# A change to a kernel

A Trainium2 kernel in raw Bass. Each change is traced through the code before it is run; then its result is given, and at the end why.

## The inputs

From the reference program:

~~~python
D_MODEL = 1024
BATCH = 1
SEQ = 256
DEPTH = 2
DEC_BATCH = 8
DEC_SEQ = 4
PAST_LEN = 2048
PAGE_SIZE = 128
N_AB_LAYERS = (DEPTH + 1) // 2
N_C_LAYERS = DEPTH // 2
H_A = 8
N_A = 64
C_A = H_A * N_A
W_LORA = 64
A_LORA = 64
G_LORA = 128
A_SHIFT_COLS = 3 * C_A + W_LORA + A_LORA + G_LORA
RWKV_GN_EPS = 64e-5
H_B = 4
DK_B = 128
DV_B = 128
C_B = H_B * DV_B
RET_CHUNK = 128
ROPE_THETA = 10000.0
RET_GN_EPS = 1e-5
AB_COLS = A_SHIFT_COLS + 2 * H_B * DK_B + 2 * C_B
H_C = 8
DK_C = 128
DV_C = 128
C_C = H_C * DV_C
CONV_W = 4
GDN_CHUNK = 64
N_QKV_C = 2 * H_C * DK_C + C_C
C_COLS = N_QKV_C + 2 * H_C + C_C
D_FF = 2816
LN_EPS = 1e-5
DEEPNORM_ALPHA = (2 * DEPTH) ** 0.25
DEEPNORM_BETA = (8 * DEPTH) ** -0.25
kernel_name = 'rwkv7_retnet_gdn_macaron_deepnorm_step'
~~~

## The kernel

This version passes the check below. Parts that the changes do not touch are left out, as marked.

~~~python
from contextlib import ExitStack
import numpy as np
import concourse.bass as bass
from concourse import mybir
F32 = mybir.dt.float32
F32R = mybir.dt.float32r
ALU = mybir.AluOpType
ACT = mybir.ActivationFunctionType
P = 128
D = 1024
DT = D // P
SEQ, DB, DS = 256, 8, 4
NS = DB * DS
T = SEQ + NS
F = 2816
FT = F // P
ALPHA = 4.0 ** 0.25
LN_EPS = 1e-5
RWKV_EPS = 64e-5
RET_EPS = 1e-5
# ... lines 21 to 33 left out
for _f, _m in ((0, None), (None, "ab"), (1, None), (2, None), (None, "gdn"), (3, None)):
    if _f is not None:
        STAGES += [(f"up{_f}", "up", 2 * FT), (f"down{_f}", "down", 2 * DT)]
    elif _m == "ab":
        STAGES += [("za", "za", ZA), ("zb", "zb", ZB), ("abo", "abo", DT)]
# ... lines 39 to 45 stand in the diff
def layout_constants():
    s = np.arange(P)[:, None]
    t = np.arange(P)[None, :]
# ... lines 49 to 52 left out
    allc["mean"] = np.full((P, P), 1.0 / D)
# ... lines 54 to 67 left out
    first = np.zeros(T, bool)
# ... lines 69 to 73 left out
    allc["eps"] = np.tile(np.array([LN_EPS, 4 * LN_EPS, RWKV_EPS, RET_EPS, 1e-6, 1.0])[None], (P, 1))
# ... lines 75 to 98 left out
    for group in (allc, ab, gd):
# ... lines 100 to 105 left out
        arrays.append(np.ascontiguousarray(np.concatenate(parts, 1)))
# ... lines 107 to 109 left out
PCOLS = {}
_at = 0
for _n, _w in (("ln_g", 48), ("ln_b", 48), ("mu", ZA), ("w0", 4), ("a0", 4), ("kk", 4), ("ka", 4), ("rk", 4),
               ("gng", 4), ("gnb", 4), ("rgg", 4), ("rgb", 4), ("conv", 4 * QKV), ("ng", 1), ("alog", 1),
               ("dtb", 1)):
# ... lines 115 to 126 stand in the diff
            for name in ("Y", "X" if l < LEVELS - 1 else "XT"):
                jobs.extend((name, tag, j, c, l) for j in range(2) for c in range(2))
    norm(0)
    jobs.extend((k, t) for k in ("lora_w", "lora_a", "gate") for t in range(4))
    jobs.extend(("l2", t) for t in range(4))
    jobs.extend(("bonus", t) for t in range(4))
    jobs.extend(("nat", j, m) for m in NAT_ORDER for j in range(3))
    jobs.extend(("gram", j, e, q) for j in range(2) for q in range(2) for e in range(2))
    jobs.extend(("MV", j, c) for j in range(2) for c in range(2))
# ... lines 136 to 138 left out
        jobs.extend((k, j, c) for k in ("OH", "QG") for c in range(2))
# ... lines 140 to 144 left out
    jobs.extend((k, t) for k in ("gnm", "gnv") for t in range(4))
# ... lines 146 to 179 left out
def bank_of(key):
    return JOBS[key] % JOB_BANKS
# ... lines 182 to 185 left out
    for name, kind, n in STAGES:
# ... lines 187 to 192 left out
TABLE, UNITS, _ = stage_table()
# ... lines 194 to 207 left out
PHASES = ["ffn0", "norm0", "ab0", "norm1", "ffn1", "norm2", "ffn2", "norm3", "gdn0", "norm4", "ffn3", "norm5"]
PHASE_STAGES = {ph: ([f"up{ph[3]}", f"down{ph[3]}"] if ph[:3] == "ffn" else []) for ph in PHASES}
PHASE_STAGES["ab0"] = ["za", "zb", "abo"]
# ... lines 211 to 216 stand in the diff
MIX_NAMES = {"blk", "id64", "rot", "cos", "sin", "rdec", "rdec4", "zeta", "zeta4", "xi", "xi4", "sel8"}
M_COLS = 25728
A_Z, A_KT, A_BATCH = 0, 0, 1152
# ... lines 220 to 228 left out
def delta_kernel(nc, a):
    ctx = ExitStack()
    with ctx:
        def sb(name, cols, dt=F32):
            return ctx.enter_context(nc.sbuf_tensor(name, [P] + list(cols), dt))
        _sems = {}
        def sem(name):
            if name not in _sems:
                _sems[name] = ctx.enter_context(nc.semaphore(name))
            return _sems[name]
        raw = [sb(f"raw{i}", [UW2]) for i in range(RAW)]
        whi = [sb(f"whi{i}", [UW2], F32R) for i in range(SPL)]
        wlo = [sb(f"wlo{i}", [UW2], F32R) for i in range(SPL)]
        x = sb("x", [DT, T])
        with ExitStack() as region:
            xhi_all = region.enter_context(nc.sbuf_tensor("xhi", [P, DT, TX], F32R))
            xlo_all = region.enter_context(nc.sbuf_tensor("xlo", [P, DT, TX], F32R))
# ... lines 246 to 251 stand in the diff
        cst = sb("cst", [CONST_ALL.shape[1]])
        mixc = sb("mixc", [3240])
        par = sb("par", [NPAR])
        with ExitStack() as region:
            hhi = region.enter_context(nc.sbuf_tensor("hhi", [P, FT, T], F32R))
            hlo = region.enter_context(nc.sbuf_tensor("hlo", [P, FT, T], F32R))
            sg = region.enter_context(nc.sbuf_tensor("sg", [P, 2, TX], F32))
            hb = region.enter_context(nc.sbuf_tensor("hb", [P, 2, T], F32))
            ub = region.enter_context(nc.sbuf_tensor("ub", [P, 2, TX], F32))
        M = ctx.enter_context(nc.sbuf_tensor("M", [P, M_COLS], F32))
        r3 = r[:].rearrange("p (d t) -> p d t", d=DT)
        kr = r[:].rearrange("p (t x s) -> p t x s", t=4, x=2)
        gemm = [ctx.enter_context(nc.psum_tensor(f"gemm{i}", [P, 512], F32)) for i in range(4)]
        jobb = [ctx.enter_context(nc.psum_tensor(f"job{i}", [P, 512], F32)) for i in range(JOB_BANKS)]
# ... lines 266 to 268 left out
        bank_free = [sem(f"bank_free{i}") for i in range(4)]
        filled = [sem(f"filled{i}") for i in range(JOB_BANKS)]
        drained = [sem(f"drained{i}") for i in range(JOB_BANKS)]
        x_hi, x_lo = sem("x_hi"), [sem("x_lo_even"), sem("x_lo_odd")]
        hid_hi, hid_lo = sem("hid_hi"), sem("hid_lo")
        def C(name, rows=slice(0, P)):
            at, w = CAT[name]
            src = mixc if name in MIX_NAMES else cst
            return src[rows, at:at + w]
        def pc(name, i=0, rows=slice(0, P)):
            at, _ = PCOLS[name]
            return par[rows, at + i:at + i + 1]
# ... lines 281 to 288 left out
        def full(key):
            return filled[bank_of(key)], uses_before(key) + 1
        def empty(key):
            return drained[bank_of(key)], uses_before(key)
        def out(key):
            return drained[bank_of(key)], uses_before(key) + 1
        def stage_read(eng, stage):
            kind, n, u0, use = TABLE[stage]
            for b in range(4):
                mine = sum(1 for k in range(n) if k % 4 == b and (kind != "down" or k % 2 == 0))
                if mine:
                    eng.wait_ge(bank_free[b], use[b] + mine)
# ... lines 301 to 303 left out
        def low_parts(eng, ops, version, first, src):
            for d in range(first, DT, 2):
                eng.wait_ge(x_hi, DT * version + d + 1)
                ops.tensor_tensor(xlo[:, d, :], src(d), xhi[:, d, :].bitcast(F32), ALU.subtract
                                  ).then_inc(x_lo[first], 1)
        def bc(ap, dim, n):
            v = ap.unsqueeze(dim)
            shape = list(v.shape)
            shape[dim] = n
            return v.to_broadcast(shape)
        def units(eng, n, body, peel=False, loop=True):
            loops = max((n - 2) // 4, 0) if loop else 0
            first = 1 if peel and loops else 0
# ... lines 317 to 371 left out
        def ab_tensor(pe, env):
            start, stage = env["start"], env["stage"]
            def fin(ins, key):
                ins.then_inc(filled[bank_of(key)], 1)
# ... lines 376 to 380 left out
            def behind(k):
                if k == 4:
                    pe.wait_ge(sem("const_in"), 64)
                    pe.wait_ge(sem("lora_act"), 1)
                    lora("lora_w", slice(0, 64), 12, 0)
                elif k == 5:
                    lora("lora_a", slice(64, P), 12, 0)
                elif k == 6:
                    pe.wait_ge(sem("lora_act"), 2)
                    lora("gate", slice(0, P), 13, 512)
                elif k == 7:
                    pe.wait_ge(sem("ksq"), 1)
                    for t in range(4):
                        bank = start(("l2", t))
                        fin(pe.matmul(bank[:, 0:T], C("blk"), a_tb[:, t, :], start=True, stop=True), ("l2", t))
# ... lines 396 to 726 left out
        def ab_scalar(act, env):
# ... lines 728 to 732 left out
            def rows_in(i, j, u0, use):
# ... lines 734 to 746 left out
                elif k in (4, 5, 6):
                    name, dst, bias = (("lora_w", a_ld, "w0"), ("lora_a", a_a, "a0"), ("gate", a_gate, None))[k - 4]
# ... lines 749 to 876 left out
        def ab_vector(dve, env):
# ... lines 878 to 1004 left out
            for e in range(2):
# ... lines 1006 to 1009 left out
                for xx in range(2):
                    ins = V.tensor_tensor(o[:, :, xx, :], src[:, :, xx, :], mask4("up4", 64, NROW), ALU.mult)
# ... lines 1012 to 1106 left out
            for h in range(4):
                ins = V.scalar_tensor_tensor(out=b_s[:, 1, h, :], in0=b_s[:, 0, h, :], scalar=GAMMA[h] ** P,
# ... lines 1109 to 1165 left out
        def ab_pool(pool, env):
# ... lines 1167 to 1234 left out
            for h in range(4):
                ins = G.tensor_tensor(b_vb[:, h, :, :], bc(b_vn[NROW, 2, h, :], 1, DB), bc(C("selb", NROW), 2, P),
# ... lines 1237 to 1300 left out
        def gdn_tensor(pe, env):
            start, stage = env["start"], env["stage"]
# ... lines 1303 to 1542 left out
        def gdn_scalar(act, env):
# ... lines 1544 to 1546 left out
            def done(ins, key):
# ... lines 1548 to 1561 left out
            def conv_in(k0, behind):
                def consume(i, j, u0, use):
                    k = i * 4 + (k0 + j)
                    act.wait_ge(unit_done, i * 4 + (u0 + j + 1))
                    nc.scalar.activation(g_raw[:, k, 3:3 + SEQ], gemm[j][:, 0:SEQ], ACT.Copy)
                    nc.scalar.activation(g_raw[:, k, 3 + SEQ:PADW].rearrange("p (b s) -> p b s", s=7)[:, :, 3:7],
                                         gemm[j][:, SEQ:T].rearrange("p (b s) -> p b s", s=DS), ACT.Copy
                                         ).then_inc(bank_free[j], 1)
                    if k0 or not isinstance(i, int) or i or j:
                        conv_out(i * 4 + (k0 + j - 1), (j - 1) % 2)
                    if behind and isinstance(i, int):
                        behind(4 * i + j)
# ... lines 1574 to 1613 left out
            def logs(n):
# ... lines 1615 to 1617 left out
                done(nc.scalar.activation(dst, jb(key, w).rearrange("p (h t) -> p h t", h=HC), ACT.Ln,
                                          bias=C("eps")[:, 4:5], scale=1.0 / P), key)
# ... lines 1620 to 1624 left out
            nc.scalar.activation(rows_e, rows_e, ACT.Ln, bias=C("eps", R32)[:, 5:6]).then_inc(sem("soft"), 1)
# ... lines 1626 to 1644 left out
            for l in range(1, LEVELS):
# ... lines 1646 to 1657 left out
                elif l == 4:
                    key = ("dsvk", 0)
                    act.wait_ge(*full(key))
                    for n, (dst, col) in enumerate(((q_xv, 0), (q_kd, 2))):
                        for g in range(2):
                            at = (2 * n + g) * P
                            ins = nc.scalar.activation(dst[:, g, :], jb(key)[:, at:at + P], ACT.Copy,
                                                       scale=q_tok[:, col, g:g + 1])
# ... lines 1666 to 1713 left out
        def gdn_vector(dve, env):
# ... lines 1715 to 1722 left out
            def conv(k0, behind):
                def consume(i, j, u0, use):
# ... lines 1725 to 1727 left out
                    for q in range(4):
# ... lines 1729 to 1732 left out
                        else:
                            dve.wait_ge(sem("conv"), k * 4 + q)
                            ins = V.scalar_tensor_tensor(out=g_acc[:, j % 2, :], in0=src, scalar=cw,
# ... lines 1736 to 1957 left out
        def gdn_pool(pool, env):
# ... lines 1959 to 2024 left out
            for h in range(4):
                G.tensor_tensor(g_s0[h], g_s0[h], bc(g_egc[:, h, 4:12], 2, P), ALU.mult).then_inc(sem("s0_scaled"), 1)
# ... lines 2027 to 2059 left out
        phases = PHASES
        @block.sync
        def _(sp):
# ... lines 2063 to 2079 left out
            for q in range(2):
                sp.wait_ge(sem("x_new"), DT * (n - len(LATE_SCALE)) + 4 * q + 4)
                sp.dma_start(a["y"][:, 4 * q:4 * q + 4, :], x[:, 4 * q:4 * q + 4, :]).then_inc(sem("y_stored"), 16)
            sp.wait_ge(sem("y_stored"), 32)
        def width(unit):
            return UW2 if FIRST_UNIT[unit][1] == "down" else UW1
# ... lines 2086 to 2095 left out
        def second_unit(n):
            u = TABLE[NORM_STAGE[n]][2] + TABLE[NORM_STAGE[n]][1] + 1
            return u if u < last_unit() else None
        def split_hi(act, i, c, w):
            act.wait_ge(raw_in[c % RAW], (i + (c // 4 + 1)) * 16)
            if c >= SPL:
                act.wait_ge(unit_done, i * 4 + (c - SPL + 1))
            nc.scalar.activation(whi[c % SPL][:, 0:w], raw[c % RAW][:, 0:w], ACT.Copy).then_inc(hi_ready, 1)
        def split_lo(dve, i, c, w):
            dve.wait_ge(hi_ready, i * 4 + (c + 1))
            nc.vector.tensor_tensor(wlo[c % SPL][:, 0:w], raw[c % RAW][:, 0:w],
                                    whi[c % SPL][:, 0:w].bitcast(F32), ALU.subtract).then_inc(lo_ready, 1)
        @block.tensor
        def _(pe):
            at = [0]
            def start(key):
                assert JOBS[key] == at[0], (key, at[0])
                at[0] += 1
                wait_count(pe, *empty(key))
                return jobb[bank_of(key)]
            def stage(name, version, behind=None, late=None):
# ... lines 2117 to 2123 stand in the diff
                    s = (u0 + j) % SPL
                    if kind == "down":
                        bank, parts, f0 = gemm[j - j % 2], 11, 11 * (j % 2)
                        hi, lo = hhi, hlo
                    else:
                        bank, parts, f0 = gemm[j], 8, 0
                        hi, lo = xhi_all, xlo_all
                    first_unit = isinstance(i, int) and i == 0 and j == 0
                    if first_unit and late is not None:
                        pe.wait_ge(sem("bias_hi"), k_)
                        pe.wait_ge(sem("bias_lo"), k_)
                    if kind == "down" and isinstance(i, int) and i == 0 and j < 2:
                        pe.wait_ge(hid_lo, FT * version + 11 * (j + 1))
                    if kind != "down" or j % 2 == 0:
                        wait_count(pe, bank_free[j], i + use[j])
                    for q in range(parts):
# ... lines 2140 to 2145 stand in the diff
                        pe.matmul(bank[:, 0:w_], wlo[s][:, w], hi[:, f0 + q, 0:w_], start=False, stop=False)
# ... lines 2147 to 2154 stand in the diff
                    mm.then_inc(unit_done, 1)
                    if behind:
                        behind(4 * i + j)
                units(pe, n, body, peel=True, loop=kind not in WRITTEN_OUT)
            def keep_warm(n, count=WARM):
                if f"norm{n}" == phases[-1]:
                    return
                names = [name for name, _, _ in STAGES]
                bank_use = TABLE[names[names.index(NORM_STAGE[n]) + 1]][3][0]
# ... lines 2164 to 2192 stand in the diff
                    ab_tensor(pe, env)
                elif kind == "gdn":
                    gdn_tensor(pe, env)
        @block.scalar
        def _(act):
            chain = [0]
            def link(ins):
                chain[0] += 1
                ins.then_inc(sem("act_chain"), 1)
                act.wait_ge(sem("act_chain"), chain[0])
            def stage(name, consume):
                kind, n, u0, use = TABLE[name]
                def body(i, j):
                    w = next_width(u0, kind, i, j)
                    if kind not in SPLIT_FIRST:
                        consume(i, j, u0, use)
                    if w and not left_to_norm(name, i, j):
                        split_hi(act, i, u0 + j + 2, w)
                    if kind in SPLIT_FIRST:
                        consume(i, j, u0, use)
                units(act, n, body, peel=u0 == 0 or kind in SPLIT_FIRST, loop=kind not in WRITTEN_OUT)
            def silu(i, j, u0, use):
                if j % 2 == 0:
                    act.wait_ge(unit_done, i * 4 + (u0 + j + 1))
                    if j == 0 or j == 2:
                        wait_count(act, bank_free[j + 1], i + use[j + 1])
                    nc.scalar.activation(sg[:, j // 2, 0:T], gemm[j][:, 0:T], ACT.Silu).then_inc(bank_free[j], 1)
            def late_stage(name, k):
                kind, n, u0, use = TABLE[name]
                def body(i, j):
# ... lines 2223 to 2229 stand in the diff
            def idle(i, j, u0, use):
# ... lines 2231 to 2265 stand in the diff
                    if f"norm{n}" != phases[-1]:
                        nc.scalar.activation(xhi[:, d, :], r3[:, d, :], ACT.Identity, bias=b).then_inc(x_hi, 1)
                    else:
                        nc.scalar.activation(x[:, d, :], r3[:, d, :], ACT.Identity, bias=b).then_inc(sem("x_new"), 1)
                if f"norm{n}" != phases[-1]:
                    for d in range(DT):
                        nc.scalar.activation(x[:, d, :], r3[:, d, :], ACT.Identity, bias=pc("ln_b", n * DT + d)
# ... lines 2273 to 2275 left out
            for q in range(2):
                split_hi(act, 0, q, UW1)
                act.wait_ge(sem(f"x_in{q}"), 16)
                for d in range(4 * q, 4 * q + 4):
                    nc.scalar.activation(xhi[:, d, :], x[:, d, :], ACT.Copy).then_inc(x_hi, 1)
            act.wait_ge(sem("scratch_set"), 1)
            env = dict(link=link, stage=stage, idle=idle)
            for ph in phases:
                kind, n = ph[:-1], int(ph[-1])
                if kind == "ffn":
                    preload(ACT.Silu)
                    if n == 0:
# ... lines 2288 to 2294 stand in the diff
                    ab_scalar(act, env)
                elif kind == "gdn":
                    gdn_scalar(act, env)
        @block.vector
        def _(dve):
            chain = [0]
            def link(ins):
                chain[0] += 1
                ins.then_inc(sem("dve_chain"), 1)
                dve.wait_ge(sem("dve_chain"), chain[0])
            def stage(name, consume):
                kind, n, u0, use = TABLE[name]
                def body(i, j):
                    w = next_width(u0, kind, i, j)
                    if kind not in SPLIT_FIRST:
                        consume(i, j, u0, use)
                    if w and not left_to_norm(name, i, j):
                        split_lo(dve, i, u0 + j + 2, w)
                    if kind in SPLIT_FIRST:
                        consume(i, j, u0, use)
                units(dve, n, body, peel=u0 == 0 or kind in SPLIT_FIRST, loop=kind not in WRITTEN_OUT)
            def gated(ffn):
                def consume(i, j, u0, use):
                    if j % 2 == 1:
                        h = j // 2
                        dve.wait_ge(unit_done, i * 4 + (u0 + j + 1))
                        dve.wait_ge(bank_free[j - 1], i + (use[j - 1] + 1))
                        wait_count(dve, hid_lo, i * 2 + FT * ffn)
                        nc.vector.tensor_tensor(hb[:, h, :], sg[:, h, 0:T], gemm[j][:, 0:T],
                                                ALU.mult).then_inc(bank_free[j], 1)
                return consume
# ... lines 2326 to 2349 stand in the diff
                            return
                        bank, d = j - 1, i * 2 + j // 2
                        if late is not None:
                            dve.wait_ge(sem("x_late"), d + (DT * late + 1))
                    else:
                        bank, d = j, i * 4 + j
                    dve.wait_ge(unit_done, i * 4 + (u0 + j + 1))
# ... lines 2357 to 2380 stand in the diff
                                                  ALU.subtract)
                    if d < DT - 1:
# ... lines 2383 to 2412 stand in the diff
                for d in (4 * q, 4 * q + 2):
                    dve.wait_ge(x_hi, d + 1)
                    nc.vector.tensor_tensor(xlo[:, d, :], x[:, d, :], xhi[:, d, :].bitcast(F32), ALU.subtract
                                            ).then_inc(x_lo[0], 1)
            env = dict(link=link, stage=stage, residual=residual)
            for ph in phases:
                kind, n = ph[:-1], int(ph[-1])
                if kind == "ffn":
                    if n == 0:
# ... lines 2422 to 2428 stand in the diff
                    ab_vector(dve, env)
                elif kind == "gdn":
                    gdn_vector(dve, env)
        @block.gpsimd
        def _(pool):
            nc.gpsimd.memset(act_scratch[:], 1.0).then_inc(sem("scratch_set"), 1)
            nc.gpsimd.memset(rstd[:], 1.0).then_inc(sem("scale_set"), 1)
            chain = [0]
            def link(ins):
                chain[0] += 1
                ins.then_inc(sem("pool_chain"), 1)
# ... lines 2440 to 2445 stand in the diff
                    if d == 0:
                        continue
                    ins = nc.gpsimd.tensor_tensor(xsum[:], r3[:, 0, :] if d == 1 else xsum[:], r3[:, d, :], ALU.add)
                    if d < DT - 2:
                        link(ins)
                ins.then_inc(sem("summed"), 1)
            def split_hidden(ffn):
                use = TABLE[f"up{ffn}"][3]
                def tile(i, h):
                    f = i * 2 + h
                    if ffn == 0:
                        pool.wait_ge(bank_free[2 * h + 1], i + (use[2 * h + 1] + 1))
# ... lines 2458 to 2461 left out
                    nc.gpsimd.tensor_tensor(hlo[:, f, :], hb[:, h, :], hhi[:, f, :].bitcast(F32),
                                            ALU.subtract).then_inc(hid_lo, 1)
                with pool.Fori(0, FT // 2) as i:
                    tile(i, 0)
                    tile(i, 1)
            def late_x(ffn):
# ... lines 2468 to 2473 stand in the diff
            low_parts(pool, nc.gpsimd, 0, 1, lambda d: x[:, d, :])
            pool.dma_start(cst[:], a["const"]).then_inc(sem("const_in"), 16)
            pool.dma_start(mixc[:, 0:CONST_AB.shape[1]], a["const_ab"]).then_inc(sem("const_in"), 16)
            pool.dma_start(par[:], a["par"]).then_inc(sem("const_in"), 16)
            pool.dma_start(g2w2, a["lora"]).then_inc(sem("const_in"), 16)
            for ph in phases:
# ... lines 2480 to 2505 left out
def lay_out(i):
# ... lines 2507 to 2510 left out
    for name, kind, n in STAGES:
# ... lines 2512 to 2539 left out
    par = np.zeros((P, NPAR), f)
# ... lines 2541 to 2543 left out
    put("ln_g", _tiles(i["ln_g"].reshape(-1)))
    put("ln_b", _tiles(i["ln_b"].reshape(-1)))
    for name, key in (("mu", "rwkv_mu"), ("w0", "rwkv_w0"), ("a0", "rwkv_a0"), ("kk", "rwkv_k_k"), ("ka", "rwkv_k_a"),
                      ("rk", "rwkv_r_k"), ("gng", "rwkv_gn_g"), ("gnb", "rwkv_gn_b"), ("rgg", "ret_gn_g"),
                      ("rgb", "ret_gn_b")):
# ... lines 2549 to 2590 left out
~~~

## The check

Each version is built for the chip and then run in the instruction-level simulator with its race detector on. The run must end, and the outputs must be finite and agree with the reference within bounds. A version can fail by a data race, a semaphore race, a deadlock, NaN or inf, wrong values, a read of memory that it has not written, or a refusal by the build. The simulator fills memory that was never written with NaN and refuses most reads of bytes that still belong to an earlier tile.

## Change 1, to the kernel above

~~~diff
--- before.py
+++ after.py
@@ -39,7 +39,7 @@
     else:
         STAGES += [("ba", "ba", 1), ("qk", "conv", 16), ("v", "conv", 8), ("zg", "gate", 8), ("gdo", "out", DT)]
 SPLIT_FIRST = ("conv", "gate", "za", "zb")
-WRITTEN_OUT = ("za", "zb", "abo")
+WRITTEN_OUT = ("za", "zb", "abo", "down")
 WARM = 16
 ZA_ORDER = [12, 13, 4, 5, 6, 7, 0, 1, 2, 3, 8, 9, 10, 11]
 ZPW = 1 + SEQ + DB * 5
@@ -115,12 +115,14 @@
     PCOLS[_n] = (_at, _w)
     _at += _w
 NPAR = _at
-LN_B = PCOLS["ln_b"][0]
+LN_B, LN_G = PCOLS["ln_b"][0], PCOLS["ln_g"][0]
 JOB_BANKS = 4
 NAT_ORDER = (0, 3, 1, 2)
 def plan_jobs():
     jobs = []
     def norm(n):
+        if n in (0, 2, 3, 5):
+            jobs.append(("first", n))
         jobs.extend([("mean", n), ("var", n)])
     def invert(tag):
         for l in range(1, LEVELS):
@@ -211,6 +213,9 @@
 PHASE_STAGES["gdn0"] = ["ba", "qk", "v", "zg", "gdo"]
 NORM_STAGE = {0: "down0", 1: "abo", 2: "down1", 3: "down2", 4: "gdo", 5: "down3"}
 LATE_SCALE = {1: 1, 2: 2, 4: 3}
+LATE_OF = {f: n for n, f in LATE_SCALE.items()}
+EARLY = {0: 0, 2: 1, 3: 2, 5: 3}
+BOTH = 2
 TX = T + 2
 X_VERSION = {0: 1, 1: 3, 2: 4, 3: 5, 4: 7}
 FFN_VERSION = {0: 0, 1: 3, 2: 4, 3: 7}
@@ -246,6 +251,8 @@
         xhi, xlo = xhi_all[:, :, 0:T], xlo_all[:, :, 0:T]
         s0_space = sb("s0_space", [2 * DT * TX])
         rstd = sb("rstd", [TX])
+        first_mean = sb("first_mean", [T])
+        rest_mean = sb("rest_mean", [T])
         xsum = sb("xsum", [T])
         act_scratch = sb("act_scratch", [2])
         r = sb("r", [DT * T])
@@ -2117,7 +2124,8 @@
                 kind, n, u0, use = TABLE[name]
                 w_ = T if late is None else TX
                 if late is not None:
-                    var_bank = start(("var", late))
+                    if late != BOTH:
+                        var_bank = start(("var", late))
                     k_ = sorted(LATE_SCALE).index(late) + 1
                 def body(i, j):
                     pe.wait_ge(lo_ready, i * 4 + (u0 + j + 1))
@@ -2140,6 +2148,8 @@
                         w = slice(q * P, (q + 1) * P)
                         first = q == 0 and f0 == 0
                         last = q == parts - 1 and (kind != "down" or j % 2 == 1)
+                        if first_unit and late == BOTH and q == DT - 1:
+                            rest(late)
                         if first_unit and kind != "down":
                             pe.wait_ge(x_hi, DT * version + q + 1)
                         pe.matmul(bank[:, 0:w_], whi[s][:, w], hi[:, f0 + q, 0:w_], start=first, stop=False)
@@ -2147,8 +2157,10 @@
                         if first_unit and kind != "down":
                             pe.wait_ge(x_lo[q % 2], DT // 2 * version + q // 2 + 1)
                         mm = pe.matmul(bank[:, 0:w_], whi[s][:, w], lo[:, f0 + q, 0:w_], start=False, stop=last)
-                        if first_unit and late is not None:
-                            pe.wait_ge(sem("squared"), DT * late + q + 1)
+                        if first_unit and late == BOTH and q == DT - 1:
+                            spread(late)
+                        if first_unit and late is not None and late != BOTH:
+                            pe.wait_ge(sem("squared"), DT * (late // 2) + q + 1)
                             sq = pe.matmul(var_bank[:, 0:T], C("mean"), x[:, q, :], start=q == 0, stop=q == DT - 1)
                             if q == DT - 1:
                                 sq.then_inc(filled[bank_of(("var", late))], 1)
@@ -2164,29 +2176,54 @@
                 wait_count(pe, bank_free[0], bank_use)
                 for _ in range(count):
                     pe.matmul(gemm[0][:, 0:T], C("mean"), xsum[:], start=True, stop=True)
+            def first_tiles(n):
+                def behind(u):
+                    if u == 4:
+                        if n == 0:
+                            pe.wait_ge(sem("const_in"), 64)
+                        use = TABLE[NORM_STAGE[n]][3]
+                        bank = start(("first", n))
+                        for d in range(2):
+                            pe.wait_ge(bank_free[2 * d], use[2 * d] + 1)
+                        pe.matmul(bank[:, 0:T], C("mean"), r3[:, 0, :], start=True, stop=False)
+                        pe.matmul(bank[:, 0:T], C("mean"), r3[:, 1, :], start=False, stop=True
+                                  ).then_inc(filled[bank_of(("first", n))], 1)
+                return behind
+            def rest(n):
+                bank = start(("mean", n))
+                pe.wait_ge(sem("summed"), n + 1)
+                pe.matmul(bank[:, 0:T], C("mean"), xsum[:], start=True, stop=False)
+                pe.wait_ge(sem("early"), DT * EARLY[n] + DT)
+                pe.matmul(bank[:, 0:T], C("mean"), r3[:, DT - 1, :], start=False, stop=True
+                          ).then_inc(filled[bank_of(("mean", n))], 1)
+            def spread(n):
+                bank = start(("var", n))
+                pe.wait_ge(sem("squares_summed"), (DT - 2) * (EARLY[n] + 1))
+                pe.matmul(bank[:, 0:T], C("mean"), x[:, 0, :], start=True, stop=False)
+                pe.wait_ge(sem("early_sq"), DT * EARLY[n] + DT)
+                pe.matmul(bank[:, 0:T], C("mean"), x[:, DT - 1, :], start=False, stop=True
+                          ).then_inc(filled[bank_of(("var", n))], 1)
             def norm(n):
-                pe.wait_ge(sem("const_in"), 64)
+                if n == BOTH:
+                    return
+                if n in EARLY:
+                    rest(n)
+                    spread(n)
+                    keep_warm(n, 13)
+                    return
                 bank = start(("mean", n))
                 pe.wait_ge(sem("summed"), n + 1)
                 pe.matmul(bank[:, 0:T], C("mean"), xsum[:], start=True, stop=False)
                 stage_read(pe, NORM_STAGE[n])
                 pe.matmul(bank[:, 0:T], C("mean"), r3[:, DT - 1, :], start=False, stop=True
                           ).then_inc(filled[bank_of(("mean", n))], 1)
-                if n in LATE_SCALE:
-                    keep_warm(n, 4)
-                    return
-                bank = start(("var", n))
-                for d in range(DT):
-                    pe.wait_ge(sem("squared"), DT * n + d + 1)
-                    mm = pe.matmul(bank[:, 0:T], C("mean"), x[:, d, :], start=(d == 0), stop=(d == DT - 1))
-                mm.then_inc(filled[bank_of(("var", n))], 1)
-                keep_warm(n)
+                keep_warm(n, 4)
             env = dict(start=start, stage=stage)
             for ph in phases:
                 kind, n = ph[:-1], int(ph[-1])
                 if kind == "ffn":
                     stage(f"up{n}", FFN_VERSION[n], late={v: k for k, v in LATE_SCALE.items()}.get(n))
-                    stage(f"down{n}", n)
+                    stage(f"down{n}", n, first_tiles({v: k for k, v in EARLY.items()}[n]))
                 elif kind == "norm":
                     norm(n)
                 elif kind == "ab":
@@ -2223,7 +2260,10 @@
                     if not isinstance(i, int) or i or j:
                         split_hi(act, i, u0 + j + 2, next_width(u0, kind, i, j))
                     if j % 2 == 0:
-                        act.wait_ge(bank_free[j], i + (use[j] + 1))
+                        if LATE_OF[k + 1] == BOTH:
+                            act.wait_ge(sem("gate_moved"), i * 2 + (j // 2 + 1))
+                        else:
+                            act.wait_ge(bank_free[j], i + (use[j] + 1))
                         o = sg[:, j // 2, 0:T]
                         nc.scalar.activation(o, o, ACT.Silu, bias=sg[:, j // 2, T:T + 1]).then_inc(sem("gate_on"), 1)
                 units(act, n, body, peel=True)
@@ -2231,35 +2271,84 @@
                 pass
             def preload(func):
                 nc.scalar.activation(act_scratch[:, 0:1], act_scratch[:, 1:2], func)
+            def operand_edges(n):
+                nc.scalar.activation(xhi_all[:, :, T:T + 1], par[:, LN_B + DT * n:LN_B + DT * n + DT].unsqueeze(2), ACT.Copy)
+                nc.scalar.activation(xhi_all[:, :, T + 1:TX], par[:, LN_G + DT * n:LN_G + DT * n + DT].unsqueeze(2), ACT.Copy,
+                                     scale=-1.0).then_inc(sem("bias_hi"), 1)
+            def tile_parts(n, d):
+                act.wait_ge(sem("early"), DT * EARLY[n] + d + 1)
+                if n == BOTH:
+                    nc.scalar.activation(xhi[:, d, :], r3[:, d, :], ACT.Copy, scale=pc("ln_g", n * DT + d)
+                                         ).then_inc(x_hi, 1)
+                if d < DT - 1 or n != BOTH:
+                    tile_square(n, d)
+            def tile_square(n, d):
+                nc.scalar.activation(x[:, d, :], r3[:, d, :], ACT.Square).then_inc(sem("early_sq"), 1)
+            def early_tiles(n):
+                def consume(i, j, u0, use):
+                    u = 4 * i + j
+                    if u == 1 and n == BOTH:
+                        operand_edges(n)
+                    elif u == 5:
+                        if n == 0:
+                            act.wait_ge(sem("const_in"), 64)
+                        key = ("first", n)
+                        act.wait_ge(*full(key))
+                        nc.scalar.activation(first_mean[:], jobb[bank_of(key)][:, 0:T], ACT.Copy, scale=4.0
+                                             ).then_inc(drained[bank_of(key)], 1)
+                    elif u == 7:
+                        for d in range(3):
+                            tile_parts(n, d)
+                    elif u > 7 and u % 2 == 1:
+                        tile_parts(n, (u - 3) // 2)
+                return consume
+            def rest_parts(n):
+                key = ("mean", n)
+                act.wait_ge(*full(key))
+                src = jobb[bank_of(key)][:, 0:T]
+                nc.scalar.activation(rest_mean[:], src, ACT.Copy).then_inc(sem("rest"), 1)
+                nc.scalar.activation(first_mean[:], src, ACT.Square).then_inc(drained[bank_of(key)], 1)
+            def root(n):
+                act.wait_ge(*out(("var", n)))
+                eps = C("eps")[:, 1:2]
+                nc.scalar.activation(rstd[:, 0:T], rstd[:, 0:T], ACT.Sqrt, bias=eps).then_inc(sem("root"), 1)
             def norm(n):
-                if n == 0:
-                    act.wait_ge(sem("const_in"), 64)
                 preload(ACT.Sqrt)
-                late = n in LATE_SCALE
-                if late:
+                if n == BOTH:
+                    tile_parts(n, DT - 1)
                     split_hi(act, 0, second_unit(n), width(second_unit(n)))
-                    nc.scalar.activation(xhi_all[:, :, T:TX], bc(par[:, LN_B + DT * n:LN_B + DT * n + DT], 2, 2), ACT.Copy
-                                         ).then_inc(sem("bias_hi"), 1)
+                    tile_square(n, DT - 1)
+                    rest_parts(n)
+                    u = second_unit(n) + 1
+                    split_hi(act, 0, u, width(u))
+                    root(n)
+                    return
+                if n in EARLY:
+                    tile_parts(n, DT - 1)
+                    rest_parts(n)
+                    root(n)
+                    if second_unit(n):
+                        split_hi(act, 0, second_unit(n), width(second_unit(n)))
+                    finish_norm(n)
+                    return
+                split_hi(act, 0, second_unit(n), width(second_unit(n)))
+                nc.scalar.activation(xhi_all[:, :, T:TX], bc(par[:, LN_B + DT * n:LN_B + DT * n + DT], 2, 2), ACT.Copy
+                                     ).then_inc(sem("bias_hi"), 1)
                 for d in range(DT):
                     if d < DT - 1:
-                        act.wait_ge(sem("centred"), (DT - 1) * n + d + 1)
+                        act.wait_ge(sem("centred"), (DT - 1) * (n // 2 - n // 4) + d + 1)
                     else:
                         act.wait_ge(*out(("mean", n)))
-                    if late:
-                        nc.scalar.activation(xhi[:, d, :], r3[:, d, :], ACT.Copy, scale=pc("ln_g", n * DT + d)
-                                             ).then_inc(x_hi, 1)
+                    nc.scalar.activation(xhi[:, d, :], r3[:, d, :], ACT.Copy, scale=pc("ln_g", n * DT + d)
+                                         ).then_inc(x_hi, 1)
                     nc.scalar.activation(x[:, d, :], r3[:, d, :], ACT.Square).then_inc(sem("squared"), 1)
-                if second_unit(n) and not late:
-                    split_hi(act, 0, second_unit(n), width(second_unit(n)))
-                if late:
-                    u = second_unit(n) + 1
-                    split_hi(act, 0, u, width(u))
+                u = second_unit(n) + 1
+                split_hi(act, 0, u, width(u))
                 act.wait_ge(*full(("var", n)))
-                eps = C("eps")[:, (0 if n in (1, 4) else 1):][:, 0:1]
+                eps = C("eps")[:, 0:1]
                 nc.scalar.activation(rstd[:, 0:T], jobb[bank_of(("var", n))][:, 0:T], ACT.Sqrt,
                                      bias=eps).then_inc(drained[bank_of(("var", n))], 1)
-                if late:
-                    return
+            def finish_norm(n):
                 for d in range(DT):
                     act.wait_ge(sem("scaled"), DT * (n - sum(k < n for k in LATE_SCALE)) + d + 1)
                     b = pc("ln_b", n * DT + d)
@@ -2288,7 +2377,7 @@
                         stage("up0", silu)
                     else:
                         late_stage(f"up{n}", n - 1)
-                    stage(f"down{n}", idle)
+                    stage(f"down{n}", early_tiles({v: k for k, v in EARLY.items()}[n]))
                 elif kind == "norm":
                     norm(n)
                 elif kind == "ab":
@@ -2326,24 +2415,48 @@
             def late_stage(name, k):
                 kind, n, u0, use = TABLE[name]
                 V = nc.vector
+                both = LATE_OF[k + 1] == BOTH
                 def body(i, j):
                     h = j // 2
                     dve.wait_ge(unit_done, i * 4 + (u0 + j + 1))
                     if j % 2 == 0:
                         wait_count(dve, sem("hidden"), i * 2 + (FT * k + h - 1))
                         V.tensor_tensor(sg[:, h, :], gemm[j][:, 0:TX], rstd[:], ALU.mult).then_inc(bank_free[j], 1)
+                        if both:
+                            dve.wait_ge(bank_free[j], i + (use[j] + 1))
+                            V.scalar_tensor_tensor(out=sg[:, h, 0:T], in0=rest_mean[:], scalar=sg[:, h, T + 1:TX],
+                                                   in1=sg[:, h, 0:T], op0=ALU.mult, op1=ALU.add
+                                                   ).then_inc(sem("gate_moved"), 1)
                     else:
                         V.tensor_tensor(ub[:, h, :], gemm[j][:, 0:TX], rstd[:], ALU.mult).then_inc(bank_free[j], 1)
+                        if both:
+                            dve.wait_ge(bank_free[j], i + (use[j] + 1))
+                            V.scalar_tensor_tensor(out=ub[:, h, 0:T], in0=rest_mean[:], scalar=ub[:, h, T + 1:TX],
+                                                   in1=ub[:, h, 0:T], op0=ALU.mult, op1=ALU.add
+                                                   ).then_inc(sem("up_moved"), 1)
                     if not isinstance(i, int) or i or j:
                         split_lo(dve, i, u0 + j + 2, next_width(u0, kind, i, j))
                     if j % 2 == 1:
-                        dve.wait_ge(bank_free[j], i + (use[j] + 1))
+                        if both:
+                            dve.wait_ge(sem("up_moved"), i * 2 + (h + 1))
+                        else:
+                            dve.wait_ge(bank_free[j], i + (use[j] + 1))
                         dve.wait_ge(sem("gate_on"), i * 2 + (FT * k + h + 1))
                         wait_count(dve, hid_lo, i * 2 + (FT * (k + 1) + h - 1))
                         V.scalar_tensor_tensor(out=hb[:, h, :], in0=ub[:, h, 0:T], scalar=ub[:, h, T:T + 1],
                                                in1=sg[:, h, 0:T], op0=ALU.add, op1=ALU.mult).then_inc(sem("hidden"), 1)
                 units(dve, n, body, peel=True)
-            def residual(scale, kind, late=None):
+            def centre(n, d, use):
+                if d == 2:
+                    dve.wait_ge(*out(("first", n)))
+                for t in ((0, 1, 2) if d == 2 else (d,)):
+                    dve.wait_ge(bank_free[2 * (t % 2)], use[2 * (t % 2)] + t // 2 + 1)
+                    nc.vector.tensor_tensor(r3[:, t, :], r3[:, t, :], first_mean[:], ALU.subtract
+                                            ).then_inc(sem("early"), 1)
+                if n == BOTH and d > 2:
+                    for t in ((0, 1, 2) if d == 3 else (d - 1,)):
+                        unscaled_low(n, t)
+            def residual(scale, kind, late=None, early=None):
                 def consume(i, j, u0, use):
                     if kind == "down":
                         if j % 2 == 0:
@@ -2357,24 +2470,82 @@
                     nc.vector.scalar_tensor_tensor(out=r3[:, d, :], in0=x[:, d, :], scalar=scale,
                                                    in1=gemm[bank][:, 0:T], op0=ALU.mult,
                                                    op1=ALU.add).then_inc(bank_free[bank], 1)
+                    if kind == "down" and d >= 2:
+                        centre(early, d, use)
                 return consume
             def unscaled_low(n, d):
                 dve.wait_ge(x_hi, DT * X_VERSION[n] + d + 1)
                 nc.vector.scalar_tensor_tensor(out=xlo[:, d, :], in0=r3[:, d, :], scalar=pc("ln_g", n * DT + d),
                                                in1=xhi[:, d, :].bitcast(F32), op0=ALU.mult, op1=ALU.subtract
                                                ).then_inc(x_lo[d % 2], 1)
+            def deviation(n):
+                dve.wait_ge(*full(("var", n)))
+                dve.wait_ge(*out(("mean", n)))
+                nc.vector.tensor_tensor(rstd[:, 0:T], jobb[bank_of(("var", n))][:, 0:T], first_mean[:], ALU.subtract
+                                        ).then_inc(drained[bank_of(("var", n))], 1)
+            def inverse(n):
+                dve.wait_ge(sem("root"), EARLY[n] + 1)
+                link(nc.vector.reciprocal(rstd[:, 0:T], rstd[:, 0:T]))
+            def low_edges(n):
+                k_ = sorted(LATE_SCALE).index(n) + 1
+                dve.wait_ge(sem("bias_hi"), k_)
+                if n == BOTH:
+                    nc.vector.tensor_tensor(xlo_all[:, :, T:T + 1], par[:, LN_B + DT * n:LN_B + DT * n + DT].unsqueeze(2),
+                                            xhi_all[:, :, T:T + 1].bitcast(F32), ALU.subtract)
+                    nc.vector.scalar_tensor_tensor(out=xlo_all[:, :, T + 1:TX],
+                                                   in0=par[:, LN_G + DT * n:LN_G + DT * n + DT].unsqueeze(2), scalar=-1.0,
+                                                   in1=xhi_all[:, :, T + 1:TX].bitcast(F32), op0=ALU.mult,
+                                                   op1=ALU.subtract).then_inc(sem("bias_lo"), 1)
+                else:
+                    nc.vector.tensor_tensor(xlo_all[:, :, T:TX], bc(par[:, LN_B + DT * n:LN_B + DT * n + DT], 2, 2),
+                                            xhi_all[:, :, T:TX].bitcast(F32), ALU.subtract).then_inc(sem("bias_lo"), 1)
             def norm(n, stage_name):
                 if n == 0:
                     dve.wait_ge(sem("scale_set"), 1)
-                    dve.wait_ge(sem("const_in"), 64)
                 stage_read(dve, stage_name)
-                late = n in LATE_SCALE
-                if late:
+                if n == BOTH:
+                    unscaled_low(n, DT - 1)
                     split_lo(dve, 0, second_unit(n), width(second_unit(n)))
-                    k_ = sorted(LATE_SCALE).index(n) + 1
-                    dve.wait_ge(sem("bias_hi"), k_)
-                    nc.vector.tensor_tensor(xlo_all[:, :, T:TX], bc(par[:, LN_B + DT * n:LN_B + DT * n + DT], 2, 2),
-                                            xhi_all[:, :, T:TX].bitcast(F32), ALU.subtract).then_inc(sem("bias_lo"), 1)
+                    low_edges(n)
+                    deviation(n)
+                    u = second_unit(n) + 1
+                    split_lo(dve, 0, u, width(u))
+                    inverse(n)
+                    nc.vector.tensor_tensor(rest_mean[:], rest_mean[:], rstd[:, 0:T], ALU.mult).then_inc(sem("moved"), 1)
+                    dve.wait_ge(sem("moved"), 1)
+                    return
+                if n in EARLY:
+                    k_ = EARLY[n]
+                    dve.wait_ge(sem("rest"), k_ + 1)
+                    def take_rest(d):
+                        nc.vector.tensor_tensor(r3[:, d, :], r3[:, d, :], rest_mean[:], ALU.subtract
+                                                ).then_inc(sem("even"), 1)
+                    take_rest(0)
+                    deviation(n)
+                    take_rest(1)
+                    take_rest(2)
+                    if second_unit(n):
+                        split_lo(dve, 0, second_unit(n), width(second_unit(n)))
+                    inverse(n)
+                    done = sum(k < n for k in (0, 3, 5))
+                    for d in range(DT):
+                        if d < 3:
+                            dve.wait_ge(sem("even"), 3 * done + d + 1)
+                        else:
+                            dve.wait_ge(sem("rest_taken"), 5 * done + d - 2)
+                        nc.vector.scalar_tensor_tensor(out=r3[:, d, :], in0=r3[:, d, :], scalar=pc("ln_g", n * DT + d),
+                                                       in1=rstd[:, 0:T], op0=ALU.mult, op1=ALU.mult
+                                                       ).then_inc(sem("scaled"), 1)
+                    if f"norm{n}" != phases[-1]:
+                        for d in range(DT):
+                            dve.wait_ge(x_hi, DT * X_VERSION[n] + d + 1)
+                            nc.vector.scalar_tensor_tensor(out=xlo[:, d, :], in0=r3[:, d, :],
+                                                           scalar=pc("ln_b", n * DT + d),
+                                                           in1=xhi[:, d, :].bitcast(F32), op0=ALU.add,
+                                                           op1=ALU.subtract).then_inc(x_lo[d % 2], 1)
+                    return
+                split_lo(dve, 0, second_unit(n), width(second_unit(n)))
+                low_edges(n)
                 dve.wait_ge(*full(("mean", n)))
                 for d in range(DT):
                     ins = nc.vector.tensor_tensor(r3[:, d, :], r3[:, d, :], jobb[bank_of(("mean", n))][:, 0:T],
@@ -2383,30 +2554,13 @@
                         ins.then_inc(sem("centred"), 1)
                     else:
                         ins.then_inc(drained[bank_of(("mean", n))], 1)
-                    if late and d > 0:
+                    if d > 0:
                         unscaled_low(n, d - 1)
-                if late:
-                    unscaled_low(n, DT - 1)
-                    u = second_unit(n) + 1
-                    split_lo(dve, 0, u, width(u))
-                    dve.wait_ge(*out(("var", n)))
-                    link(nc.vector.reciprocal(rstd[:, 0:T], rstd[:, 0:T]))
-                    return
-                if second_unit(n):
-                    split_lo(dve, 0, second_unit(n), width(second_unit(n)))
+                unscaled_low(n, DT - 1)
+                u = second_unit(n) + 1
+                split_lo(dve, 0, u, width(u))
                 dve.wait_ge(*out(("var", n)))
                 link(nc.vector.reciprocal(rstd[:, 0:T], rstd[:, 0:T]))
-                for d in range(DT):
-                    nc.vector.scalar_tensor_tensor(out=r3[:, d, :], in0=r3[:, d, :], scalar=pc("ln_g", n * DT + d),
-                                                   in1=rstd[:, 0:T], op0=ALU.mult, op1=ALU.mult
-                                                   ).then_inc(sem("scaled"), 1)
-                if f"norm{n}" != phases[-1]:
-                    for d in range(DT):
-                        dve.wait_ge(x_hi, DT * X_VERSION[n] + d + 1)
-                        nc.vector.scalar_tensor_tensor(out=xlo[:, d, :], in0=r3[:, d, :],
-                                                       scalar=pc("ln_b", n * DT + d),
-                                                       in1=xhi[:, d, :].bitcast(F32), op0=ALU.add,
-                                                       op1=ALU.subtract).then_inc(x_lo[d % 2], 1)
             for q in range(2):
                 split_lo(dve, 0, q, UW1)
                 dve.wait_ge(sem(f"x_in{q}"), 16)
@@ -2422,7 +2576,8 @@
                         stage("up0", gated(n))
                     else:
                         late_stage(f"up{n}", n - 1)
-                    stage(f"down{n}", residual(2.0 * ALPHA, "down", n - 1 if n else None))
+                    stage(f"down{n}", residual(2.0 * ALPHA, "down", n - 1 if n else None,
+                                                 {v: k for k, v in EARLY.items()}[n]))
                 elif kind == "norm":
                     norm(n, NORM_STAGE[n])
                 elif kind == "ab":
@@ -2440,6 +2595,28 @@
                 pool.wait_ge(sem("pool_chain"), chain[0])
             def sum_tiles(n):
                 kind, _, _, use = TABLE[NORM_STAGE[n]]
+                if n in EARLY:
+                    k_ = DT * EARLY[n]
+                    for d in range(1, DT - 1):
+                        pool.wait_ge(sem("early"), k_ + d + 1)
+                        ins = nc.gpsimd.tensor_tensor(xsum[:], r3[:, 0, :] if d == 1 else xsum[:], r3[:, d, :], ALU.add)
+                        if d < DT - 2:
+                            link(ins)
+                        else:
+                            ins.then_inc(sem("summed"), 1)
+                        pool.wait_ge(sem("early_sq"), k_ + d + 1)
+                        if d > 1:
+                            pool.wait_ge(sem("squares_summed"), (DT - 2) * EARLY[n] + d - 1)
+                        nc.gpsimd.tensor_tensor(x[:, 0, :], x[:, 0, :], x[:, d, :], ALU.add
+                                                ).then_inc(sem("squares_summed"), 1)
+                    if n != BOTH:
+                        pool.wait_ge(sem("rest"), EARLY[n] + 1)
+                        for d in range(3, DT):
+                            if d == DT - 1:
+                                pool.wait_ge(sem("early"), k_ + DT)
+                            nc.gpsimd.tensor_tensor(r3[:, d, :], r3[:, d, :], rest_mean[:], ALU.subtract
+                                                    ).then_inc(sem("rest_taken"), 1)
+                    return
                 for d in range(DT - 1):
                     bank = 2 * (d % 2) if kind == "down" else d % 4
                     pool.wait_ge(bank_free[bank], use[bank] + (d // 2 if kind == "down" else d // 4) + 1)
@@ -2468,6 +2645,8 @@
                 n = {v: k for k, v in LATE_SCALE.items()}[ffn]
                 for d in range(DT):
                     link(nc.gpsimd.tensor_tensor(x[:, d, :], r3[:, d, :], rstd[:, 0:T], ALU.mult))
+                    if n == BOTH:
+                        link(nc.gpsimd.tensor_tensor(x[:, d, :], x[:, d, :], rest_mean[:], ALU.subtract))
                     nc.gpsimd.tensor_scalar(x[:, d, :], x[:, d, :], pc("ln_g", n * DT + d), pc("ln_b", n * DT + d),
                                             ALU.mult, ALU.add).then_inc(sem("x_late"), 1)
             env = dict(link=link)
~~~

### Trace

1. Hunks in order.
- `WRITTEN_OUT` gains "down": down stages unrolled, `i` an int.
- `LN_G`; job `("first", n)` for n in 0, 2, 3, 5 shifts every later job bank.
- `LATE_OF`, `EARLY`, `BOTH = 2`.
- SBUF `first_mean`, `rest_mean`, [128, 288] fp32, 2304 bytes per partition together.
- PE `stage`: for late 2, `rest`/`spread` inside the first unit of up2; `squared` index `DT * (late // 2)`.
- PE `first_tiles`, `rest`, `spread`, new `norm`; the `const_in` wait moves to u == 4 of down0.
- ACT `late_stage` waits on `gate_moved`; new `operand_edges`, `tile_parts`, `early_tiles`, `rest_parts`, `root`, `finish_norm`; `centred` index.
- DVE `late_stage` corrections, `centre`, `deviation`, `inverse`, `low_edges`, new `norm`; `const_in` wait removed.
- Pool `sum_tiles` early branch (`xsum`, `x[:, 0]`, `r3[:, 3:]`); `late_x` subtracts `rest_mean`.

2. Job order. The plan gives first, mean, var for early norms. PE starts first in down (u == 4), then mean and var in `norm`. For n = 2, `rest(2)` and `spread(2)` run in up2 at q = 7, after first 2 in down1, so the assert in `start` holds. The space total cannot be formed, because sizes are left out.

3. `squared`: only norms 1 and 4 increment now, 8 each. Late 1 waits 8·(1//2)+q+1 = 1..8, which matches. Late 4 waits 8·(4//2)+q+1 = 17..24. Is 17 reached? Norm 1 brings the count to 8 and norm 4 to 16. `tile_square` increments `early_sq`, not `squared`, so norms 0, 2, 3, 5 add nothing. The only printed increment is the `.then_inc(sem("squared"), 1)` in the non-early ACT `norm`. In the passing code the wait was `DT * late + q + 1` = 33..40, met by five norms of 8, so no other incrementer is needed to explain it. `centred` uses `n // 2 - n // 4`: 0 for n = 1, 1 for n = 4, which matches 7 increments per norm. The `squared` wait lacks that correction: `late // 2` = 2 for late 4. PE blocks at q = 0 of the first unit of up3, waiting for 17 with the semaphore at most 16. A deadlock is certain if the run gets that far. The remaining steps look for earlier faults.

4. Down0 on PE, u == 4. Tile 0 finishes at unit 1 (bank 0) and tile 1 at unit 3 (bank 2). The waits `bank_free[2*d] >= use+1` follow the DVE residual writes of `r3[:, 0]` and `r3[:, 1]`. PE already waited for `bank_free[0] >= 1+use` at unit 4. Could bank_free[0] move past its value unordered? The next increment (d = 2) needs unit 5, which comes later on PE. ACT at u == 5 waits `full(first)`, copies with scale 4 (2 tiles of 8, the mean matrix holds 1/1024), and increments `drained`. DVE `centre` at d == 2 waits `out(first)` before it overwrites r3 tiles 0 and 1, so PE's reads are finished. `const_in` reaches DVE through ACT's wait at u == 5, before any `pc("ln_g")` read on DVE.

5. `centre` after its own residual write: d = 3 waits `bank_free[2] >= use+2`, d = 7 waits `use+4`. These are the increments of the residual writes, so the read-after-write on DVE is closed.

6. `x` overwritten with squares. ACT `tile_square(d)` writes `x[:, d]` after `early >= k+d+1`, which follows the residual read of `x[:, d]`, and for late stages the `x_late` wait. ACT schedule: u = 7 handles tiles 0–2, u = 9 tile 3, u = 15 tile 6, and `norm` tile 7. Is there a cycle with weight splitting? Tile d is centred after unit 2d+1. At u = 2d+3, ACT waits on it before `split_hi` of unit u+2, while units up to u+1 are already split. DVE for n = 2 at d = 3 (unit 7) waits `x_hi` for tiles 0–2, which ACT produces at u = 7 needing only `early` 3 from unit 5. At d = 7 it waits for tile 6, from ACT u = 15. No cycle forms.

7. Pool: `xsum` reads r3 tiles after `early`; the `x[:, 0]` adds wait `early_sq` and their own `squares_summed` chain, 6 per norm, matching PE's `(DT - 2) * (EARLY+1)`. `xsum` write at d == 1 against PE's `keep_warm` reads from the earlier norm: ordered through `early` ← `unit_done` of later PE matmuls, which complete in program order per the Trainium skill's page "PSUM — Partial Sum Buffer".

8. `rest_parts`: ACT reads the mean bank twice. `first_mean` is overwritten after `full(mean)`, which follows `early >= k+8`, so the centre reads are done. DVE `take_rest(0..2)` writes r3 after `rest`. Do ACT's squares of those tiles precede it? `rest` is incremented by a later ACT instruction, and the squares of tiles 0–2 were issued far earlier. Pool writes `r3[:, 7]` after `rest`, while ACT `tile_square(7)` read it just before `rest_parts` on the same engine. The link is the `rest` increment by a later instruction on that engine; it is the thinnest spot here, and no wait on `early_sq` 8 sits on Pool. PE's r3 reads close through `full(mean)`.

9. `deviation` waits `full(var)` and `out(mean)`, writes `rstd`, and increments `drained`. `root` waits `out(var)`, and `inverse` waits `root` = EARLY+1. `even` 3 per norm and `rest_taken` 5 per norm match `done` = 0, 1, 2 for n = 0, 3, 5. For n = 2, the write `rest_mean *= rstd` follows `inverse` ← `root` ← ACT after `rest_parts`.

10. `operand_edges(2)` at u = 1 of down1 writes the xhi edge columns. PE's up1 reads of them are tied to ACT through `bank_free`/`unit_done` waits in ACT `late_stage`. `bias_hi` counts 1, 2, 3 for norms 1, 2, 4 in order. `gate_moved` and `up_moved` are used only in up2, 11 each, with waits `i*2+h+1`. Where Pool calls `late_x`, and what it waits on before reading `rest_mean`, is left out.

11. Weighing. Steps 4–10 find no certain fault in ffn0 through norm4; the write-after-read of step 8 and the unseen wait of step 10 are only possible races. The `squared` wait of 17 against a ceiling of 16 in up3 is unsatisfiable on every schedule. The forecast is a deadlock at the start of ffn3.

Verdict before the run: it deadlocks (chance of passing: 3 in 100).

### Result

The version deadlocked.

~~~text
DeadlockException: Deadlock detected!
simulate(): machine quiescent with 47 timeline(s) still parked — deadlock:
  core 0 I-10668: parked on SemWait { wait: SyncWait { sync_type: semaphore, id: 106, ant_name: Some("unit_done"), wait_mode: sem_ge_imm, wait_value: Some(260), wait_reg: None }, receive_overhead_ns: 8 }
  core 0 I-13002: parked on SemWait { wait: SyncWait { sync_type: semaphore, id: 104, ant_name: Some("hi_ready"), wait_mode: sem_ge_imm, wait_value: Some(262), wait_reg: None }, receive_overhead_ns: 7 }
  core 0 I-14035: parked on SemWait { wait: SyncWait { sync_type: semaphore, id: 105, ant_name: Some("lo_ready"), wait_mode: sem_ge_reg, wait_value: None, wait_reg: Some("SP_tmp_672") }, receive_overhead_ns: 0 }
  core 0 I-14121: parked on SemWait { wait: SyncWait { sync_type: semaphore, id: 234, ant_name: Some("hidden"), wait_mode: sem_ge_reg, wait_value: None, wait_reg: Some("Pool_tmp_13865") }, receive_overhead_ns: 8 }
[cut]
~~~

## Trying a fix

Step 3 of the trace found it: the `squared` wait of 17 in up3 exceeds 16. The message shows no such wait before its cut, but `unit_done` 260 is up3's first unit, and `hi_ready` 262 is the low split of unit 261, which is stuck behind that unit.

~~~diff
--- before.py
+++ after.py
@@ -2161,5 +2161,5 @@
                             spread(late)
                         if first_unit and late is not None and late != BOTH:
-                            pe.wait_ge(sem("squared"), DT * (late // 2) + q + 1)
+                            pe.wait_ge(sem("squared"), DT * (late // 2 - late // 4) + q + 1)
                             sq = pe.matmul(var_bank[:, 0:T], C("mean"), x[:, q, :], start=q == 0, stop=q == DT - 1)
                             if q == DT - 1:
~~~

The new base is 0 for norm 1 and 8 for norm 4, so the waits are 1 to 8 and 9 to 16, each met by the square of its own tile. No space or instruction is added. The other printed counts, `centred`, `scaled`, `early`, `rest` and `summed`, agree. Left to risk: races or wrong values in up3, down3 and norm5, which the deadlock hid, and accuracy of the final output. These paths mirror earlier ones that ran, so passing is likely. Chance of passing: 88 in 100.

The patched version passed the check.

The run confirms that norm 4's waits of 9 to 16 are met and that no fault was hidden behind them in this check; the patched version was not run on a chip. The patch cures the fault and gives up no overlap and no part of the change. That unit 261 is "stuck behind that unit" rests on `SPL`, which is not printed. No other printed count needs mending.

## Why change 1 failed

The rule comes from the code: a wait above the total of its increments is never met. Before the change every norm added 8 to `squared`, so a base that counted all earlier norms was right. The early norms no longer add to it, so only norm 1 comes before norm 4 on this semaphore, while the new base `late // 2` counts two norms there. The same wait would hang a chip; the Trainium skill's "Debugging Trainium Hangs" lists unsatisfiable semaphore waits as a cause.

The trace in hindsight. The trace's forecast was right, and step 3 decided it.

Step 10 is false in "11 each": up2 has `2 * FT` = 44 units, so `gate_moved` and `up_moved` get 22 each. Step 6's "Tile d is centred after unit 2d+1" fails for tiles 0 and 1, centred at d == 2, after unit 5. Its "At u = 2d+3" fails for them too: ScalarE waits for both at u = 7. Step 1's "shifts every later job bank" fails for the mean and var jobs of norm 5: four inserted jobs precede them and `JOB_BANKS` is 4, so they keep their banks.

Step 8's possible race, Pool writing `r3[:, 7]` after ScalarE's `tile_square`, is unchanged in the patched version. Its order rests on `rest` being incremented by a later instruction of the same engine, and the detector accepted it. Step 10's `late_x` doubt rested on left-out lines, and step 2's space total could not be formed; the pass clears both for this check.

To carry over. When a change moves some phases off a counting semaphore, recount its increments and evaluate each rewritten wait formula for every phase that still uses it, the last one included.
